# A change to a kernel

A Trainium2 kernel in Tile. Each change is traced through the code before it is run; then its result is given, and at the end why.

## The inputs

From the reference program:

~~~python
D_MODEL = 1024
BATCH = 1
SEQ = 512
DEPTH = 2
A_PATTERNS = ((128, 1), (512, 4), (2048, 16))
A_GROUPS = 3
A_HEADS = 8
A_HEAD_DIM = 64
A_WIDTH = A_HEADS * A_HEAD_DIM
A_BLOCK = 128
M_HEADS = 16
M_Q_LORA = 256
M_KV_LORA = 128
M_NOPE = 64
M_ROPE = 32
M_V = 64
M_WIDTH = M_HEADS * M_V
ROPE_THETA = 10000.0
Q_BLOCK = 128
REL_BUCKETS = 32
REL_MAX_DIST = 2048
N_BIAS_HEADS = A_GROUPS * A_HEADS
EPS = 1e-6
NEG_INF = -1e30
SPLIT_SIZES = (3 * A_GROUPS * A_WIDTH, A_WIDTH, M_Q_LORA, M_KV_LORA, M_ROPE, M_WIDTH, 2 * D_MODEL)
D_IN = sum(SPLIT_SIZES)
SPLIT_IDX = tuple(sum(SPLIT_SIZES[:i + 1]) for i in range(len(SPLIT_SIZES) - 1))
kernel_name = 'hybrid_dilated_mla_gated_block'
_drawn_inputs = setup_inputs
def setup_inputs(seed: int = 0) -> dict:
    key = jax.random.key(seed)
    ks = jax.random.split(key, 16)
    n = jax.random.normal
    f32 = jnp.float32
    x = n(ks[0], (BATCH, SEQ, D_MODEL), f32)
    c = n(ks[1], (BATCH, D_MODEL), f32)
    positions = jnp.broadcast_to(jnp.arange(SEQ, dtype=jnp.int32)[None], (BATCH, SEQ))
    w_ada = n(ks[2], (DEPTH, D_MODEL, 3 * D_MODEL), f32) * (0.5 * D_MODEL ** -0.5)
    b_ada = n(ks[3], (DEPTH, 3 * D_MODEL), f32) * 0.01
    norm_g = 1.0 + 0.01 * n(ks[4], (DEPTH, D_MODEL), f32)
    w_in = n(ks[5], (DEPTH, D_MODEL, D_IN), f32) * D_MODEL ** -0.5
    q_norm_g = 1.0 + 0.01 * n(ks[6], (DEPTH, M_Q_LORA), f32)
    w_uq = n(ks[7], (DEPTH, M_Q_LORA, M_HEADS * (M_NOPE + M_ROPE)), f32) * M_Q_LORA ** -0.5
    kv_norm_g = 1.0 + 0.01 * n(ks[8], (DEPTH, M_KV_LORA), f32)
    w_ukv = n(ks[9], (DEPTH, M_KV_LORA, M_HEADS * (M_NOPE + M_V)), f32) * M_KV_LORA ** -0.5
    w_out_a = n(ks[10], (DEPTH, A_WIDTH, D_MODEL), f32) * A_WIDTH ** -0.5
    w_out_b = n(ks[11], (DEPTH, M_WIDTH, D_MODEL), f32) * M_WIDTH ** -0.5
    w_o = n(ks[12], (DEPTH, D_MODEL, D_MODEL), f32) * D_MODEL ** -0.5
    rel_bias = n(ks[13], (REL_BUCKETS, N_BIAS_HEADS), f32) * 0.5
    final_norm_g = 1.0 + 0.01 * n(ks[14], (D_MODEL,), f32)
    return {'x': x, 'c': c, 'positions': positions, 'w_ada': w_ada, 'b_ada': b_ada, 'norm_g': norm_g,
            'w_in': w_in, 'q_norm_g': q_norm_g, 'w_uq': w_uq, 'kv_norm_g': kv_norm_g, 'w_ukv': w_ukv,
            'w_out_a': w_out_a, 'w_out_b': w_out_b, 'w_o': w_o, 'rel_bias': rel_bias, 'final_norm_g': final_norm_g}
def setup_inputs(seed=0):
    import zlib
    import numpy as np
    out = dict(_drawn_inputs(seed))
    spreads = {}
    factors = {'b_ada': 8.0,
     'norm_g': 8.0,
     'q_norm_g': 8.0,
     'w_uq': 2.794,
     'kv_norm_g': 8.0,
     'rel_bias': 4.104,
     'final_norm_g': 5.751}
    for name, (base, spread) in spreads.items():
        noise = np.random.default_rng([zlib.crc32(name.encode()), seed]).standard_normal(out[name].shape)
        drawn = base * np.exp(spread * noise) if base else spread * noise
        out[name] = __import__('jax').numpy.asarray(drawn.astype(out[name].dtype))
    for name, factor in factors.items():
        out[name] = (out[name] * factor).astype(out[name].dtype)
    return out
~~~

## The kernel

This version passes the check below.

~~~python
import math
from contextlib import ExitStack
import numpy as np
import concourse.bass as bass
import concourse.tile as tile
from concourse import mybir
from concourse._compat import with_exitstack
F32 = mybir.dt.float32
F32R = mybir.dt.float32r
I32 = mybir.dt.int32
AF = mybir.ActivationFunctionType
ALU = mybir.AluOpType
D = 1024
S = 512
DEPTH = 2
NT = 4
KC = 8
REL_BUCKETS = 32
REL_MAX_DIST = 2048
EPS = 1e-6
NEG = -1e30
MAGIC = 12582912.0
SA = 0.125
COL_Q, COL_K, COL_V = 0, 1536, 3072
COL_AZ = 4608
COL_CQ = 5120
COL_CKV = 5376
COL_KR = 5504
COL_MZ = 5536
COL_GATE = 6560
UW = 384
BW = UW + 512
INV_FREQ = [float.fromhex(t) for t in (
    '0x1.0000000000000p+0', '0x1.1feb340000000p-1', '0x1.43d1360000000p-2', '0x1.6c310e0000000p-3',
    '0x1.99999a0000000p-4', '0x1.ccab840000000p-5', '0x1.030dc60000000p-5', '0x1.235a720000000p-6',
    '0x1.47ae140000000p-7', '0x1.7089380000000p-8', '0x1.9e7c700000000p-9', '0x1.d22a500000000p-10',
    '0x1.0624de0000000p-10', '0x1.26d42c0000000p-11', '0x1.4b96c00000000p-12', '0x1.74eea60000000p-13')]
C_EYE, C_MASK, C_SEL, C_FREQ, C_SGN, C_W = 0, 128, 640, 768, 769, 770
def _t5_bucket(dist):
    exact = REL_BUCKETS // 2
    d = np.maximum(dist, 1).astype(np.float32)
    large = exact + (np.log(d / np.float32(exact)) / np.float32(math.log(REL_MAX_DIST / exact))
                     * np.float32(REL_BUCKETS - exact)).astype(np.int32)
    return np.where(dist < exact, dist, np.minimum(large, REL_BUCKETS - 1))
def _split12(v, n):
    out = []
    for _ in range(n - 1):
        m, e = math.frexp(v)
        p = math.ldexp(math.floor(m * 4096.0), e - 12)
        out.append(p)
        v -= p
    out.append(float(np.float32(v)))
    return out
def _consts():
    c = np.zeros((128, C_W), np.float32)
    c[:, C_EYE:C_EYE + 128] = np.eye(128, dtype=np.float32)
    tok = np.arange(128)
    c[:, C_MASK + 384:C_MASK + 512] = np.where(tok[None, :] <= tok[:, None], 0.0, NEG)
    r = np.arange(64)
    m = np.arange(128)
    c[:64, C_SEL:C_SEL + 128] = (r[:, None] % 32 == m[None, :] % 32)
    c[:64, C_FREQ] = np.array(INV_FREQ, np.float32)[r % 16]
    c[:64, C_SGN] = np.where((r >= 32) & (r < 48), -1.0, 1.0)
    oh = np.zeros((REL_BUCKETS, BW), np.float32)
    bm = np.zeros((24, BW), np.float32)
    for e in range(UW):
        j = 255 - e
        if 0 <= j <= 128:
            oh[_t5_bucket(np.array(j)), e] = 1.0
        else:
            bm[:, e] = NEG
    for g in (1, 2):
        for e in range(256):
            delta = 127 - e
            x = UW + 256 * (g - 1) + e
            if delta >= 0 and (g == 1 or delta % 4 == 0):
                oh[_t5_bucket(np.array(4 * delta)), x] = 1.0
            else:
                bm[:, x] = NEG
    return c, oh, bm
def f32(ap):
    return ap.bitcast(F32)
@with_exitstack
def trunk(ctx, tc, x, c, positions, w_ada, b_ada, norm_g, w_in, q_norm_g, w_uq, kv_norm_g, w_ukv,
          w_out_a, w_out_b, w_o, rel_bias, final_norm_g, cst, ohb, bmask, out):
    nc = tc.nc
    V, A, G, T = nc.vector, nc.scalar, nc.gpsimd, nc.tensor
    dma = nc.sync.dma_start
    cp = ctx.enter_context(tc.tile_pool(name="cp", bufs=1))
    sb = ctx.enter_context(tc.tile_pool(name="sb", bufs=1))
    dp = ctx.enter_context(tc.tile_pool(name="dp", bufs=1, space=bass.MemoryType.DRAM))
    ps = ctx.enter_context(tc.tile_pool(name="ps", bufs=1, space=bass.MemoryType.PSUM))
    BUFS = dict(hTh=8, hTl=8, stage=3, wh=3, wl=3, qh=4, ql=4, kh=4, kl=4, v=12, lat=6, p=8, ph=4, pl=4,
                pth=3, ptl=3, zs=2, yy=2, bias=3, acc=2, ahl=1)
    cnt = [0]
    def nm(s):
        cnt[0] += 1
        return f"{s}_{cnt[0]}"
    def t2(tag, dt=F32, shape=(128, 512)):
        return sb.tile(list(shape), dt, tag=tag, name=nm(tag), bufs=BUFS[tag])
    def small(shape, tag, bufs=2, dt=F32):
        return sb.tile(list(shape), dt, tag=tag, name=nm(tag), bufs=bufs)
    def bank(tag, dt=F32):
        return ps.tile([128, 512], dt, tag=tag, name=nm(tag), bufs=dict(pj=2, s=3, t=2, o=1)[tag])
    def mm(o, l, r, start, stop):
        T.matmul(o, l, r, start=start, stop=stop, skip_group_check=True)
    cs = cp.tile([128, C_W], F32, name="cs")
    dma(cs, cst)
    eye = cs[:, C_EYE:C_EYE + 128]
    mask = cs[:, C_MASK:C_MASK + 512]
    eye_r = cp.tile([128, 128], F32R, name="eye_r")
    V.tensor_copy(eye_r, eye)
    sel_r = cp.tile([64, 128], F32R, name="sel_r")
    V.tensor_copy(sel_r, cs[:64, C_SEL:C_SEL + 128])
    one_f = t2("acc", F32, (128, 128))
    V.memset(one_f, 1.0)
    one_r = cp.tile([128, 128], F32R, name="one_r")
    V.tensor_copy(one_r, one_f)
    one2 = one_r[:, 0:2]
    def col8(src, n):
        t = cp.tile([128, n], F32, name=nm("col"))
        dma(t, src.rearrange("(k p) -> p k", p=128))
        return t
    c_raw = col8(c[0], KC)
    cact = cp.tile([128, KC], F32, name="cact")
    A.activation(cact, c_raw, AF.Tanh, scale=0.5)
    V.tensor_scalar(cact, cact, 1.0, 0.5, ALU.add, ALU.mult)
    V.tensor_tensor(cact, cact, c_raw, ALU.mult)
    chl = cp.tile([128, KC, 2], F32R, name="chl")
    A.activation(chl[:, :, 0], cact, AF.Copy)
    V.tensor_tensor(chl[:, :, 1], cact, f32(chl[:, :, 0]), ALU.subtract)
    def split(dst_h, dst_l, src, lo=None):
        A.activation(dst_h, src, AF.Copy)
        (lo or G).tensor_tensor(dst_l, src, f32(dst_h), ALU.subtract)
    def load_w(src, nk, cols):
        st = sb.tile([128, 1024], F32, tag="stage", name=nm("stage"), bufs=BUFS["stage"])
        st = st[:, :nk * cols].rearrange("p (k c) -> p k c", k=nk)
        dma(st, src.rearrange("(k p) c -> p k c", p=128))
        return st
    def wpair(nk, cols):
        return tuple(sb.tile([128, 1024], F32R, tag=t, name=nm(t), bufs=BUFS[t])[:, :nk * cols]
                     .rearrange("p (k c) -> p k c", k=nk) for t in ("wh", "wl"))
    def wload(src, nk, cols):
        st = load_w(src, nk, cols)
        w = wpair(nk, cols)
        split(*w, st)
        return w
    def proj(o, w, rhs, nk, first=True):
        wh, wl = w
        for k in range(nk):
            xh, xl = rhs[k]
            mm(o, wh[:, k, :], xh, first and k == 0, False)
            mm(o, wl[:, k, :], xh, False, False)
            mm(o, wh[:, k, :], xl, False, k == nk - 1)
    def ada_cols(l, c0, dst, bcol, on_pe=False):
        st = load_w(w_ada[l][:, c0:c0 + 128], KC, 128)
        pj = bank("pj")
        if on_pe:
            wh, wl = wpair(KC, 128)
            split(wh, wl, st)
            for k in range(KC):
                mm(pj[:, 0:2], wh[:, k, :], chl[:, k, :], k == 0, False)
                mm(pj[:, 0:2], wl[:, k, :], chl[:, k, :], False, k == KC - 1)
            t = small([128, 2], "adt")
            V.tensor_copy(t, pj[:, 0:2])
            V.scalar_tensor_tensor(dst, t[:, 0:1], t[:, 1:2], bcol, ALU.add, ALU.add)
            return
        acc = t2("acc", F32, (128, 128))
        V.tensor_scalar(acc, st[:, 0, :], cact[:, 0:1], None, ALU.mult)
        for k in range(1, KC):
            V.scalar_tensor_tensor(acc, st[:, k, :], cact[:, k:k + 1], acc, ALU.mult, ALU.add)
        hl = t2("ahl", F32R, (128, 256))
        split(hl[:, :128], hl[:, 128:], acc)
        mm(pj[:, 0:2], hl[:, :128], one2, True, False)
        mm(pj[:, 0:2], hl[:, 128:], one2, False, True)
        V.tensor_tensor(dst, pj[:, 0:1], bcol, ALU.add)
    def rsqrt(v, n):
        vh = small([128, n], "rs_vh")
        V.tensor_scalar(vh, v, -0.5, None, ALU.mult)
        iy = small([128, n], "rs_i", dt=I32)
        V.tensor_scalar(iy, v.bitcast(I32), 1, None, ALU.arith_shift_right)
        y = small([128, n], "rs_y")
        V.tensor_scalar(y.bitcast(I32), iy, -1.0, float(0x5f3759df), ALU.mult, ALU.add)
        t = small([128, n], "rs_t")
        for _ in range(4):
            V.tensor_tensor(t, y, y, ALU.mult)
            V.tensor_tensor(t, t, vh, ALU.mult)
            V.scalar_tensor_tensor(y, t, 1.5, y, ALU.add, ALU.mult)
        return y
    def mean_sq_bc(tiles_groups, denoms):
        st = bank("pj")
        first = True
        ng = len(tiles_groups)
        for g, tiles in enumerate(tiles_groups):
            for i, xt in enumerate(tiles):
                sq = t2("p")
                V.tensor_tensor(sq, xt, xt, ALU.mult)
                sh, sl = t2("ph", F32R), t2("pl", F32R)
                split(sh, sl, sq)
                for t in range(NT):
                    o = st[:, 2 * (g * NT + t):2 * (g * NT + t) + 2]
                    mm(o, sh[:, 128 * t:128 * t + 128], one2, first, False)
                    mm(o, sl[:, 128 * t:128 * t + 128], one2, False, i == len(tiles) - 1)
                    first = False
        n = NT * ng
        v = small([128, n], "ms")
        for g in range(ng):
            V.tensor_scalar(v[:, g * NT:(g + 1) * NT],
                            st[:, 2 * g * NT:2 * (g + 1) * NT].rearrange("p (n t) -> p n t", t=2)[:, :, 0],
                            1.0 / denoms[g], EPS, ALU.mult, ALU.add)
        r = rsqrt(v, n)
        res = []
        for g in range(ng):
            bc = bank("pj")
            dh, dl = t2("ph", F32R), t2("pl", F32R)
            for t in range(NT):
                sl_ = slice(128 * t, 128 * t + 128)
                rc = r[:, g * NT + t:g * NT + t + 1]
                A.activation(dh[:, sl_], eye, AF.Copy, scale=rc)
                V.scalar_tensor_tensor(dl[:, sl_], eye, rc, f32(dh[:, sl_]), ALU.mult, ALU.subtract)
                mm(bc[:, sl_], one_r, dh[:, sl_], t == 0, False)
                mm(bc[:, sl_], one_r, dl[:, sl_], False, True)
            res.append(bc)
        return res
    def make_h(xT, Ac, Bc):
        bc, = mean_sq_bc([xT], [D])
        res = []
        for k in range(KC):
            u = t2("p")
            V.tensor_tensor(u, xT[k], bc, ALU.mult)
            hh, hl = t2("hTh", F32R), t2("hTl", F32R)
            A.activation(hh, u, AF.Identity, scale=Ac[:, k:k + 1], bias=Bc[:, k:k + 1])
            V.tensor_scalar(u, u, Ac[:, k:k + 1], Bc[:, k:k + 1], ALU.mult, ALU.add)
            G.tensor_tensor(hl, u, f32(hh), ALU.subtract)
            res.append((hh, hl))
        return res
    def ada_AB(l, first=False):
        ng = col8(norm_g[l], KC)
        bs = col8(b_ada[l][0:2 * D], 2 * KC)
        Ac = cp.tile([128, KC], F32, name=nm("Ac"))
        Bc = cp.tile([128, KC], F32, name=nm("Bc"))
        for i in range(KC):
            ada_cols(l, D + 128 * i, Ac[:, i:i + 1], bs[:, KC + i:KC + i + 1])
            V.scalar_tensor_tensor(Ac[:, i:i + 1], Ac[:, i:i + 1], 1.0, ng[:, i:i + 1], ALU.add, ALU.mult)
            ada_cols(l, 128 * i, Bc[:, i:i + 1], bs[:, i:i + 1], on_pe=first)
        return Ac, Bc
    def ada_gate(l):
        Gc = cp.tile([128, KC], F32, name=nm("Gc"))
        bs = col8(b_ada[l][2 * D:], KC)
        for i in range(KC):
            ada_cols(l, 2 * D + 128 * i, Gc[:, i:i + 1], bs[:, i:i + 1])
        V.tensor_scalar(Gc, Gc, 0.25, None, ALU.mult)
        return Gc
    XTAGS = ["qh", "ql", "kh", "kl"] * 2
    xT = [t2(t) for t in XTAGS]
    for t in range(NT):
        xs = sb.tile([128, 1024], F32, tag="stage", name=nm("stage"), bufs=BUFS["stage"])
        dma(xs, x[0, 128 * t:128 * t + 128, :])
        xh, xl = (a[:, 0, :] for a in wpair(1, D))
        split(xh, xl, xs)
        for k4 in range(2):
            pj = bank("pj")
            for i in range(4):
                k = 4 * k4 + i
                mm(pj[:, 128 * i:128 * i + 128], xh[:, 128 * k:128 * k + 128], eye_r, i == 0, False)
                mm(pj[:, 128 * i:128 * i + 128], xl[:, 128 * k:128 * k + 128], eye_r, False, True)
            for i in range(4):
                e = V.tensor_copy if i % 2 else A.copy
                e(xT[4 * k4 + i][:, 128 * t:128 * t + 128], pj[:, 128 * i:128 * i + 128])
    AB0 = ada_AB(0, True)
    bvec = dp.tile([24, BW], F32, name="bvec")
    btile = dp.tile([8, 128, 512], F32, name="btile")
    def build_bias():
        oh = sb.tile([128, 1024], F32, tag="stage", name=nm("stage"), bufs=BUFS["stage"])[:REL_BUCKETS, :BW]
        bm = sb.tile([128, 1024], F32, tag="stage", name=nm("stage"), bufs=BUFS["stage"])[:24, :BW]
        dma(oh, ohb)
        dma(bm, bmask)
        rb = cp.tile([REL_BUCKETS, 24], F32, name="rb")
        dma(rb, rel_bias)
        V.tensor_scalar(rb, rb, 1.0 / SA, None, ALU.mult)
        for c0 in range(0, BW, 512):
            n = min(512, BW - c0)
            pj = bank("pj")
            mm(pj[:24, :n], rb, oh[:, c0:c0 + n], True, True)
            V.tensor_tensor(bm[:, c0:c0 + n], bm[:, c0:c0 + n], pj[:24, :n], ALU.add)
        dma(bvec, bm)
        bv = bvec[:, :]
        for pq in range(4):
            src = bass.AP(tensor=bv.tensor, offset=bv.offset + 127 - pq, ap=[[BW, 8], [-4, 32], [1, 256]])
            dma(btile[:, 32 * pq:32 * pq + 32, 0:256], src)
        for g in (1, 2):
            src = bass.AP(tensor=bv.tensor, offset=bv.offset + 8 * g * BW + UW + 256 * (g - 1) + 127,
                          ap=[[BW, 8], [-1, 128], [1, 128]])
            dma(btile[:, :, 128 + 128 * g:256 + 128 * g], src)
    build_bias()
    TQe = cp.tile([128, 512], F32, name="TQe")
    TQo = cp.tile([128, 512], F32, name="TQo")
    def build_rope():
        pi_ = t2("yy", I32)
        dma(pi_[:64, :], positions[0:1, :].to_broadcast([64, S]))
        pos = t2("zs")[:64, :]
        V.tensor_copy(pos, pi_[:64, :])
        fr = cs[:64, C_FREQ:C_FREQ + 1]
        r = t2("yy")[:64, :]
        G.tensor_scalar(r, pos, fr, None, ALU.mult)
        e = t2("zs")[:64, :]
        k = t2("p")[:64, :]
        u = t2("p")[:64, :]
        big = _split12(2.0 * math.pi * 2048.0, 4)
        two = _split12(2.0 * math.pi, 4)
        G.memset(e, 0.0)
        for period, parts in ((2.0 * math.pi * 2048.0, big), (2.0 * math.pi, two)):
            G.tensor_scalar(k, r, 1.0 / period, None, ALU.mult)
            G.tensor_scalar(k, k, MAGIC, None, ALU.add)
            G.tensor_scalar(k, k, -MAGIC, None, ALU.add)
            for i, pt in enumerate(parts):
                G.tensor_scalar(u, k, -pt, None, ALU.mult)
                dst = r if i < 2 else e
                G.tensor_tensor(dst, dst, u, ALU.add)
        G.tensor_tensor(r, r, e, ALU.add)
        ab = t2("p")[:64, :]
        A.activation(ab[:32, :], r[:32, :], AF.Abs)
        V.tensor_scalar(ab[:32, :], ab[:32, :], -1.0, math.pi / 2, ALU.mult, ALU.add)
        lim = 3.1415925
        V.tensor_scalar(ab[32:64, :], r[32:64, :], lim, -lim, ALU.min, ALU.max)
        A.activation(TQo[:64, :], ab, AF.Sin, scale=cs[:64, C_SGN:C_SGN + 1])
        G.memset(TQo[64:128, :], 1.0)
        G.memset(TQe[0:64, :], 1.0)
        V.tensor_copy(TQe[64:128, :], TQo[0:64, :])
    build_rope()
    xd = dp.tile([KC, 128, 512], F32, name="xd")
    yd = dp.tile([12, 128, 512], F32, name="yd")
    def perm(ap, p):
        return ap.rearrange("d (t q a) -> d q t a", t=4, q=4)[:, p]
    def phase(ap, p):
        return ap.rearrange("d (i q) -> d q i", q=4)[:, p]
    def layer(l, xT, Ac, Bc, hooks):
        w = w_in[l]
        for k in range(KC):
            dma(xd[k], xT[k])
        hT = make_h(xT, Ac, Bc)
        xT.clear()
        def proj_tiles(col, cols, use):
            for i in range(cols // 128):
                wt = wload(w[:, col + 128 * i:col + 128 * i + 128], KC, 128)
                pj = bank("pj")
                proj(pj, wt, hT, KC)
                use(i, pj)
        def zgate(col):
            out_ = []
            def use(i, pj):
                z = t2("zs")
                A.activation(z, pj, AF.Tanh, scale=0.5)
                V.scalar_tensor_tensor(z, z, 1.0, pj, ALU.add, ALU.mult)
                out_.append(z)
            proj_tiles(col, 256, use)
            return out_
        def a_qk(j):
            res = []
            for g in range(3):
                pair = []
                for nm_, base in (("q", COL_Q), ("k", COL_K)):
                    col = base + 512 * g + 128 * j
                    wt = wload(w[:, col:col + 128], KC, 128)
                    pj = bank("pj")
                    proj(pj, wt, hT, KC)
                    h, lo = t2(nm_ + "h", F32R), t2(nm_ + "l", F32R)
                    src, dh, dl = pj, h, lo
                    if g > 0:
                        src = pj.rearrange("d (i q) -> d q i", q=4)
                        dh, dl = (a.rearrange("d (q i) -> d q i", q=4) for a in (h, lo))
                    elif nm_ == "q":
                        src = pj.rearrange("d (t a q) -> d t q a", t=4, q=4)
                        dh, dl = (a.rearrange("d (t q a) -> d t q a", t=4, q=4) for a in (h, lo))
                    A.activation(dh, src, AF.Copy)
                    V.tensor_tensor(dl, src, f32(dh), ALU.subtract)
                    pair.append((h, lo))
                res.append(pair)
            return res
        def v_evac(pj, n):
            v = t2("v", F32R)
            src = pj[:, :64 * n].rearrange("p (i e c) -> p i e c", e=2, c=64)
            b = v[:, :128 * n]
            hi = bass.AP(tensor=b.tensor, offset=b.offset, ap=[list(b.ap[0]), [256, n // 2], [192, 2], [1, 64]])
            lo0 = b[:, 64:128 * n]
            lo = bass.AP(tensor=b.tensor, offset=lo0.offset, ap=[list(b.ap[0]), [256, n // 2], [64, 2], [1, 64]])
            A.activation(hi, src, AF.Copy)
            V.tensor_tensor(lo, src, f32(hi), ALU.subtract)
            return v
        def a_v(half):
            res = []
            for g in range(3):
                col = COL_V + 512 * g + 256 * half
                ws = [wload(w[512 * i:512 * i + 512, col:col + 256], 4, 256) for i in range(2)]
                vt = []
                for t in range(NT):
                    pj = bank("pj")
                    o = pj[:, :256]
                    for k in range(KC):
                        xh, xl = hT[k]
                        wh, wl = ws[k // 4]
                        if g == 0:
                            ah, al = xh[:, 128 * t:128 * t + 128], xl[:, 128 * t:128 * t + 128]
                        else:
                            ah, al = phase(xh, t), phase(xl, t)
                        mm(o, ah, wh[:, k % 4, :], k == 0, False)
                        mm(o, al, wh[:, k % 4, :], False, False)
                        mm(o, ah, wl[:, k % 4, :], False, k == KC - 1)
                    vt.append(v_evac(pj, 4))
                res.append(vt)
            return res
        G0_BLOCKS = ((1, 0, 0, 256), (2, 0, 256, 256), (3, 1, 0, 256), (0, 1, 256, 128))
        def a_scores(j, e, qk, stat):
            r0 = slice(64 * e, 64 * e + 64)
            bt = t2("bias")
            dma(bt, btile[2 * j + e])
            m0, l0, m12, l12 = stat
            pieces = []
            def scores(o, g, qsl, ksl):
                (qh, ql), (kh, kl) = qk[g]
                mm(o, qsl(qh)[r0], ksl(kh)[r0], True, False)
                mm(o, qsl(qh)[r0], ksl(kl)[r0], False, False)
                mm(o, qsl(ql)[r0], ksl(kh)[r0], False, True)
            x0 = small([128, 4], "x0")
            x12 = small([128, 2, 4], "x12")
            nm0, nm12 = m0[:, e, :], m12[:, :, e, :]
            sp = [bank("s"), bank("s")]
            pp = [t2("p"), t2("p")]
            for qb, pc, c0, n in G0_BLOCKS:
                o = sp[pc][:, c0:c0 + n]
                k0 = 128 * (qb - 1) if n == 256 else 0
                scores(o, 0, lambda a: a[:, 128 * qb:128 * qb + 128], lambda a: a[:, k0:k0 + n])
                V.tensor_tensor_reduce(pp[pc][:, c0:c0 + n], o, bt[:, 256 - n:256], 1.0, -3e38,
                                       ALU.add, ALU.max, x0[:, qb:qb + 1])
            V.tensor_scalar(nm0, x0, -SA, None, ALU.mult)
            for qb, pc, c0, n in G0_BLOCKS:
                A.activation(pp[pc][:, c0:c0 + n], pp[pc][:, c0:c0 + n], AF.Exp, bias=nm0[:, qb:qb + 1],
                             scale=SA, accum_out=l0[:, e, qb:qb + 1])
            for g in (1, 2):
                o = bank("s")
                pt = t2("p")
                pp.append(pt)
                for p in range(4):
                    sl = slice(128 * p, 128 * p + 128)
                    scores(o[:, sl], g, lambda a: a[:, sl], lambda a: a[:, sl])
                    V.tensor_tensor_reduce(pt[:, sl], o[:, sl], bt[:, 128 + 128 * g:256 + 128 * g], 1.0, -3e38,
                                           ALU.add, ALU.max, x12[:, g - 1, p:p + 1])
                V.tensor_scalar(nm12[:, g - 1, :], x12[:, g - 1, :], -SA, None, ALU.mult)
                for p in range(4):
                    sl = slice(128 * p, 128 * p + 128)
                    A.activation(pt[:, sl], pt[:, sl], AF.Exp, bias=nm12[:, g - 1, p:p + 1],
                                 scale=SA, accum_out=l12[:, g - 1, e, p:p + 1])
            return pp
        def swap_blocks(dst, src, ns):
            for qb in range(4):
                for p in range(4):
                    G.tensor_copy(dst[32 * p:32 * p + 32, 0:ns, qb], src[32 * qb:32 * qb + 32, 0:ns, p])
        def a_factors(stat, e):
            m0_, l0_, m12_, l12_ = stat
            m0, l0 = m0_[:, e, :], l0_[:, e, :]
            m1, m2, l1, l2 = m12_[:, 0, e, :], m12_[:, 1, e, :], l12_[:, 0, e, :], l12_[:, 1, e, :]
            ml = small([128, 2, 4], "ml")
            V.tensor_tensor(ml[:, 0, :], m1, m2, ALU.min)
            ed = small([128, 2, 4], "ed")
            V.tensor_tensor(ed[:, 0, :], ml[:, 0, :], m1, ALU.subtract)
            V.tensor_tensor(ed[:, 1, :], ml[:, 0, :], m2, ALU.subtract)
            A.activation(ed, ed, AF.Exp)
            tl = small([128, 2, 4], "tl")
            V.tensor_tensor(tl, l12_[:, :, e, :], ed, ALU.mult)
            V.tensor_tensor(ml[:, 1, :], tl[:, 0, :], tl[:, 1, :], ALU.add)
            mn = small([128, 2, 4], "mn")
            swap_blocks(mn, ml, 2)
            M = small([128, 4], "M")
            V.tensor_tensor(M, m0, mn[:, 0, :], ALU.min)
            en = small([128, 2, 4], "en")
            V.tensor_tensor(en[:, 0, :], M, m0, ALU.subtract)
            V.tensor_tensor(en[:, 1, :], M, mn[:, 0, :], ALU.subtract)
            A.activation(en, en, AF.Exp)
            L = small([128, 2, 4], "L")
            V.tensor_tensor(L[:, 0, :], l0, en[:, 0, :], ALU.mult)
            V.tensor_tensor(L[:, 1, :], mn[:, 1, :], en[:, 1, :], ALU.mult)
            V.tensor_tensor(L[:, 0, :], L[:, 0, :], L[:, 1, :], ALU.add)
            V.reciprocal(L[:, 0, :], L[:, 0, :])
            f0 = small([128, 4], "f0")
            V.tensor_tensor(f0, en[:, 0, :], L[:, 0, :], ALU.mult)
            fn = small([128, 1, 4], "fn")
            V.tensor_tensor(fn[:, 0, :], en[:, 1, :], L[:, 0, :], ALU.mult)
            fp = small([128, 1, 4], "fp")
            swap_blocks(fp, fn, 1)
            f12 = small([128, 2, 4], "f12")
            V.tensor_tensor(f12[:, 0, :], ed[:, 0, :], fp[:, 0, :], ALU.mult)
            V.tensor_tensor(f12[:, 1, :], ed[:, 1, :], fp[:, 0, :], ALU.mult)
            return f0, f12
        evac_flip = [0]
        def evac(dst, src):
            evac_flip[0] ^= 1
            if evac_flip[0]:
                A.activation(dst, f32(src), AF.Copy)
            else:
                V.tensor_copy(dst, f32(src))
        def scaled_split(p, blocks):
            h, lo = t2("ph", F32R), t2("pl", F32R)
            for c0, n, f in blocks:
                sl = slice(c0, c0 + n)
                A.activation(h[:, sl], p[:, sl], AF.Copy, scale=f)
                V.scalar_tensor_tensor(lo[:, sl], p[:, sl], f, f32(h[:, sl]), ALU.mult, ALU.subtract)
            return h, lo
        def transposed(srcs):
            res = []
            n = 128 * len(srcs)
            for i, tag in enumerate(("pth", "ptl")):
                tp = bank("t", F32R)
                for b, s in enumerate(srcs):
                    T.transpose(tp[:, 128 * b:128 * b + 128], s[i], eye_r)
                pt = t2(tag, F32R)
                evac(pt[:, :n], tp[:, :n])
                res.append(pt)
            return res
        def cols(hl, c0):
            return tuple(a[:, c0:c0 + 128] for a in hl)
        def a_pv(e, pp, f0, f12, vt, hh):
            o = bank("o")
            vs = slice(128 * hh, 128 * hh + 128)
            def pv(osl, vtile, ptiles, c0, n, first, last):
                mm(osl, vtile[:, vs], ptiles[0][:, c0:c0 + n], first, False)
                mm(osl, vtile[:, vs], ptiles[1][:, c0:c0 + n], False, last)
            h0 = [scaled_split(pp[pc], [(c0, n, f0[:, qb:qb + 1]) for qb, pc_, c0, n in G0_BLOCKS if pc_ == pc])
                  for pc in range(2)]
            own = {0: cols(h0[1], 256), 1: cols(h0[0], 128), 2: cols(h0[0], 384), 3: cols(h0[1], 128)}
            prev = {1: cols(h0[0], 0), 2: cols(h0[0], 256), 3: cols(h0[1], 0)}
            pa = transposed([own[0], prev[1], own[1], prev[2]])
            pv(o[:, 0:256], vt[0][0], pa, 0, 256, True, False)
            pv(o[:, 128:384], vt[0][1], pa, 256, 256, False, False)
            pb = transposed([own[2], prev[3], own[3]])
            pv(o[:, 256:512], vt[0][2], pb, 0, 256, False, False)
            pv(o[:, 384:512], vt[0][3], pb, 256, 128, False, False)
            for g in (1, 2):
                hl = scaled_split(pp[1 + g], [(128 * p, 128, f12[:, g - 1, p:p + 1]) for p in range(4)])
                pt = transposed([cols(hl, 128 * p) for p in range(4)])
                for p in range(4):
                    pv(perm(o, p), vt[g][p], pt, 128 * p, 128, False, g == 2 and p == 3)
            return o
        def o_evac(y, e, o, reorder=False):
            d, r = (slice(0, 64), slice(64, 128)) if e == 0 else (slice(64, 128), slice(0, 64))
            yo, oa, ob = y[d, :], o[d, :], o[r, :]
            if reorder:
                yo = yo.rearrange("d (t a q) -> d t q a", t=4, q=4)
                oa, ob = (a.rearrange("d (t q a) -> d t q a", t=4, q=4) for a in (oa, ob))
            A.activation(yo, ob, AF.Copy)
            V.tensor_tensor(yo, oa, yo, ALU.add)
        def a_attn(j, qk, vt, z):
            stat = (small([128, 2, 4], "m0"), small([128, 2, 4], "l0"),
                    small([128, 2, 2, 4], "m12"), small([128, 2, 2, 4], "l12"))
            y = t2("yy")
            for e in range(2):
                pp = a_scores(j, e, qk, stat)
                f0, f12 = a_factors(stat, e)
                o = a_pv(e, pp, f0, f12, vt, 2 * (j % 2) + e)
                o_evac(y, e, o, True)
            G.tensor_tensor(y, y, z, ALU.mult)
            dma(yd[j], y)
        qk = a_qk(0)
        vt = a_v(0)
        z = zgate(COL_AZ)
        for j in range(4):
            a_attn(j, qk, vt, z[j % 2])
            if j < 3:
                qk = a_qk(j + 1)
            if j == 1:
                vt = a_v(1)
                z = zgate(COL_AZ + 256)
            hooks(f"a{j}")
        lat = []
        def lat_use(i, pj):
            t = t2("p")
            V.tensor_copy(t, pj)
            lat.append(t)
        proj_tiles(COL_CQ, 256, lat_use)
        proj_tiles(COL_CKV, 128, lat_use)
        gq = small([128, 2], "gq")
        dma(gq, q_norm_g[l].rearrange("(k p) -> p k", p=128))
        gkv = small([128, 1], "gkv")
        dma(gkv, kv_norm_g[l].rearrange("(k p) -> p k", p=128))
        bcs = mean_sq_bc([lat[0:2], lat[2:3]], [256, 128])
        latr = []
        for i in range(3):
            u = lat[i]
            V.scalar_tensor_tensor(u, u, gq[:, i:i + 1] if i < 2 else gkv, bcs[0 if i < 2 else 1], ALU.mult, ALU.mult)
            h, lo = t2("lat", F32R), t2("lat", F32R)
            split(h, lo, u)
            latr.append((h, lo))
        cqT, ckvT = latr[:2], latr[2:]
        st = load_w(w[:, COL_KR:COL_KR + 32], KC, 32)
        kwh, kwl = wpair(KC, 64)
        for d0, s0, n in ((0, 0, 32), (32, 16, 16), (48, 0, 16)):
            split(kwh[:, :, d0:d0 + n], kwl[:, :, d0:d0 + n], st[:, :, s0:s0 + n])
        pj = bank("pj")
        proj(pj[:64, :], (kwh, kwl), hT, KC)
        tk = t2("p")
        V.tensor_tensor(tk[:64, :], pj[:64, :], TQo[:64, :], ALU.mult)
        th, tl = t2("ph", F32R), t2("pl", F32R)
        split(th[:64, :], tl[:64, :], tk[:64, :])
        pj = bank("pj")
        mm(pj, sel_r, th[:64, :], True, False)
        mm(pj, sel_r, tl[:64, :], False, True)
        K = [(t2("kh", F32R), t2("kl", F32R)) for _ in range(4)]
        for e in range(4):
            d = slice(64, 128) if e % 2 == 0 else slice(0, 64)
            A.activation(K[e][0][d, :], pj[d, :], AF.Copy)
            V.tensor_tensor(K[e][1][d, :], pj[d, :], f32(K[e][0][d, :]), ALU.subtract)
        def m_weights(q):
            st = load_w(w_uq[l][:, 384 * q:384 * q + 384], 2, 384)
            uh, ul = (a[:, 0, :] for a in wpair(1, 1024))
            for k in range(2):
                sv = st[:, k, :].rearrange("p (i e c) -> p i e c", e=2, c=96)
                def put(off, pstep, s0, n):
                    dst = []
                    for ut in (uh, ul):
                        b = ut[:, 512 * k + off:]
                        dst.append(bass.AP(tensor=b.tensor, offset=b.offset, ap=[list(b.ap[0]), [256, 2], [pstep, 2], [1, n]]))
                    split(dst[0], dst[1], sv[:, :, :, s0:s0 + n])
                put(0, 192, 0, 64)
                put(64, 64, 64, 32)
                put(96, 64, 80, 16)
                put(112, 64, 64, 16)
            st2 = load_w(w_ukv[l][:, 512 * q:512 * q + 512], 1, 512)
            kh, kl = t2("bias", F32R), t2("bias", F32R)
            split(*(a.rearrange("p (s h c) -> p h s c", s=2, c=64) for a in (kh, kl)),
                  st2[:, 0, :].rearrange("p (h s c) -> p h s c", s=2, c=64))
            return uh, ul, kh, kl
        def m_v(kh, kl):
            vts = []
            ch, cl = ckvT[0]
            vh, vl = kh[:, 256:512], kl[:, 256:512]
            for t in range(NT):
                sl = slice(128 * t, 128 * t + 128)
                pj = bank("pj")
                o = pj[:, :256]
                mm(o, ch[:, sl], vh, True, False)
                mm(o, cl[:, sl], vh, False, False)
                mm(o, ch[:, sl], vl, False, True)
                vts.append(v_evac(pj, 4))
            return vts
        def m_k(i, kh, kl):
            ch, cl = ckvT[0]
            wh, wl = kh[:, 128 * i:128 * i + 128], kl[:, 128 * i:128 * i + 128]
            pj = bank("pj")
            mm(pj, wh, ch, True, False)
            mm(pj, wl, ch, False, False)
            mm(pj, wh, cl, False, True)
            for e in range(2):
                d = slice(0, 64) if e == 0 else slice(64, 128)
                kh_, kl_ = K[2 * i + e]
                A.activation(kh_[d, :], pj[d, :], AF.Copy)
                V.tensor_tensor(kl_[d, :], pj[d, :], f32(kh_[d, :]), ALU.subtract)
        def m_q(i, e, uh, ul):
            c0 = 256 * i + 128 * e
            pj = bank("pj")
            for k in range(2):
                xh, xl = cqT[k]
                a, b = uh[:, 512 * k + c0:512 * k + c0 + 128], ul[:, 512 * k + c0:512 * k + c0 + 128]
                mm(pj, a, xh, k == 0, False)
                mm(pj, b, xh, False, False)
                mm(pj, a, xl, False, k == 1)
            tq = t2("p")
            V.tensor_tensor(tq, pj, (TQe, TQo)[e], ALU.mult)
            h, lo = t2("qh", F32R), t2("ql", F32R)
            split(h, lo, tq)
            return h, lo
        M_BLOCKS = ((3, 0, 0), (2, 1, 0), (0, 1, 384), (1, 2, 0))
        MS = float(np.float32(96.0 ** -0.5))
        def m_head(q, vts, hh):
            qh, ql = q
            kh, kl = K[hh]
            m = small([128, 4], "mm")
            ls = small([128, 4], "ml_")
            nms = small([128, 4], "mn_")
            sp = [bank("s") for _ in range(3)]
            pp = [t2("p") for _ in range(3)]
            for qb, pc, c0 in M_BLOCKS:
                n = 128 * qb + 128
                o = sp[pc][:, c0:c0 + n]
                qs = slice(128 * qb, 128 * qb + 128)
                mm(o, qh[:, qs], kh[:, :n], True, False)
                mm(o, qh[:, qs], kl[:, :n], False, False)
                mm(o, ql[:, qs], kh[:, :n], False, True)
                pt = pp[pc][:, c0:c0 + n]
                V.tensor_tensor_reduce(pt, o, mask[:, 512 - n:512], 1.0, -3e38, ALU.add, ALU.max, m[:, qb:qb + 1])
                V.tensor_scalar(nms[:, qb:qb + 1], m[:, qb:qb + 1], -MS, None, ALU.mult)
                A.activation(pt, pt, AF.Exp, bias=nms[:, qb:qb + 1], scale=MS, accum_out=ls[:, qb:qb + 1])
            V.reciprocal(ls, ls)
            pcs = [scaled_split(pp[i], [(c0, 128 * qb + 128, ls[:, qb:qb + 1]) for qb, pc, c0 in M_BLOCKS if pc == i])
                   for i in range(3)]
            at = {qb: (pcs[pc], c0) for qb, pc, c0 in M_BLOCKS}
            o = bank("o")
            vs = slice(128 * hh, 128 * hh + 128)
            for kb in range(4):
                n = 512 - 128 * kb
                pt = transposed([cols(at[qb][0], at[qb][1] + 128 * kb) for qb in range(kb, 4)])
                mm(o[:, 128 * kb:], vts[kb][:, vs], pt[0][:, :n], kb == 0, False)
                mm(o[:, 128 * kb:], vts[kb][:, vs], pt[1][:, :n], False, kb == 3)
            return o
        for q in range(4):
            uh, ul, kh, kl = m_weights(q)
            vts = m_v(kh, kl)
            z = zgate(COL_MZ + 256 * q)
            for i in range(2):
                m_k(i, kh, kl)
                y = t2("yy")
                for e in range(2):
                    qt = m_q(i, e, uh, ul)
                    o = m_head(qt, vts, 2 * i + e)
                    o_evac(y, e, o)
                G.tensor_tensor(y, y, z[i], ALU.mult)
                dma(yd[4 + 2 * q + i], y)
            hooks(f"m{q}")
        tags = ["v"] * 12 + ["lat"] * 6 + ["qh", "ql", "kh", "kl"] + ["qh", "ql"]
        yr = []
        for i in range(12):
            y = t2("p")
            dma(y, yd[i])
            h, lo = t2(tags[2 * i], F32R), t2(tags[2 * i + 1], F32R)
            split(h, lo, y)
            yr.append((h, lo))
        yar, ymr = yr[:4], yr[4:]
        mr = []
        mtags = ["pth", "ptl"] * 3 + ["ph", "pl"] * 4 + ["p"] * 2
        for c2 in range(4):
            parts = []
            for gcol, wv, yv, tag in ((COL_GATE, w_out_a, yar, "zs"), (COL_GATE + D, w_out_b, ymr, "yy")):
                gs = []
                for i in range(2):
                    col = 256 * c2 + 128 * i
                    pj = bank("pj")
                    proj(pj, wload(w[:, gcol + col:gcol + col + 128], KC, 128), hT, KC)
                    g = t2(tag)
                    A.activation(g, pj, AF.Tanh, scale=0.5)
                    pj = bank("pj")
                    proj(pj, wload(wv[l][:, col:col + 128], len(yv), 128), yv, len(yv))
                    V.scalar_tensor_tensor(g, g, 1.0, pj, ALU.add, ALU.mult)
                    gs.append(g)
                parts.append(gs)
            for i in range(2):
                G.tensor_tensor(parts[0][i], parts[0][i], parts[1][i], ALU.add)
                ct = 2 * c2 + i
                h, lo = t2(mtags[2 * ct], F32R), t2(mtags[2 * ct + 1], F32R)
                split(h, lo, parts[0][i])
                mr.append((h, lo))
        xn = []
        Gc = hooks("gate")
        for ct in range(KC):
            xo = t2("bias")
            dma(xo, xd[ct])
            pj = bank("pj")
            proj(pj, wload(w_o[l][:, 128 * ct:128 * ct + 128], KC, 128), mr, KC)
            xt = t2(XTAGS[ct])
            V.scalar_tensor_tensor(xt, pj, Gc[:, ct:ct + 1], xo, ALU.mult, ALU.add)
            xn.append(xt)
        return xn
    ABs = {0: AB0}
    gates = {}
    for l in range(DEPTH):
        def hooks(where, l=l):
            if where == "a1":
                gates[l] = ada_gate(l)
            if where == "m1" and l + 1 < DEPTH:
                ABs[l + 1] = ada_AB(l + 1)
            if where == "gate":
                return gates[l]
        xT = layer(l, xT, ABs[l][0], ABs[l][1], hooks)
    gf = col8(final_norm_g, KC)
    bc, = mean_sq_bc([xT], [D])
    us = []
    ftags = ["v"] * 16
    for k in range(KC):
        u = t2("p")
        V.scalar_tensor_tensor(u, xT[k], gf[:, k:k + 1], bc, ALU.mult, ALU.mult)
        h, lo = t2("hTh", F32R), t2("hTl", F32R)
        split(h, lo, u)
        us.append((h, lo))
    for t in range(NT):
        for k4 in range(2):
            pj = bank("pj")
            for i in range(4):
                h, lo = us[4 * k4 + i]
                o = pj[:, 128 * i:128 * i + 128]
                mm(o, h[:, 128 * t:128 * t + 128], eye_r, i == 0, False)
                mm(o, lo[:, 128 * t:128 * t + 128], eye_r, False, True)
            ot = t2("p")
            V.tensor_copy(ot, pj)
            dma(out[0, 128 * t:128 * t + 128, 512 * k4:512 * k4 + 512], ot)
NAMES = ("x", "c", "positions", "w_ada", "b_ada", "norm_g", "w_in", "q_norm_g", "w_uq", "kv_norm_g", "w_ukv",
         "w_out_a", "w_out_b", "w_o", "rel_bias", "final_norm_g")
def kernel(**inputs):
    import concourse.bacc as bacc
    from concourse.bass_utils import run_bass_kernel_spmd
    cst, ohb, bm = _consts()
    feeds = {n: np.ascontiguousarray(inputs[n]) for n in NAMES}
    feeds.update(cst=cst, ohb=ohb, bmask=bm)
    nc = bacc.Bacc("TRN2", target_bir_lowering=False, num_devices=1)
    args = [nc.dram_tensor(f"in_{n}", a.shape, mybir.dt.from_np(a.dtype), kind="ExternalInput").ap()
            for n, a in feeds.items()]
    out = nc.dram_tensor("out_0", (1, S, D), F32, kind="ExternalOutput").ap()
    with tile.TileContext(nc) as tc:
        trunk(tc, *args, out)
    r = run_bass_kernel_spmd(nc, [{f"in_{n}": a for n, a in feeds.items()}], core_ids=[0])
    return r.results[0]["out_0"]
~~~

## The check

Each version is built for the chip and then run in the instruction-level simulator with its race detector on. The run must end, and the outputs must be finite and agree with the reference within bounds. A version can fail by a data race, a semaphore race, a deadlock, NaN or inf, wrong values, a read of memory that it has not written, or a refusal by the build. The simulator fills memory that was never written with NaN and refuses most reads of bytes that still belong to an earlier tile. Tile gives a tile its slot at its first write; tiles of one tag take their slots in the order in which the code first writes them, while other ready work may be reordered; a deadlock over slots is found when the kernel is built. The race detector takes semaphore waits and drains, with what follows from them, as order. Queue order serves between TensorE's matmuls and transposes, except in the row-tile case below; on another engine it does not order a compute instruction's write after an earlier compute instruction's read, whatever the distance. It also counts as data races, when nothing orders them, two engines on one PSUM bank and 32-partition quadrant, reads included; two matmuls from different row tiles of one tiling mode into one bank and quadrant; and two Pool instructions in which different Q7 cores both read or both write the same 16 partitions, the cores being counted from each operand's start partition. A wait on an engine's compute instruction covers its earlier compute instructions. Most reads of SBUF or PSUM bytes last written under another tensor's name are refused, padding included.

## Change 1, to the kernel above

~~~diff
--- before.py
+++ after.py
@@ -90,8 +90,8 @@
     sb = ctx.enter_context(tc.tile_pool(name="sb", bufs=1))
     dp = ctx.enter_context(tc.tile_pool(name="dp", bufs=1, space=bass.MemoryType.DRAM))
     ps = ctx.enter_context(tc.tile_pool(name="ps", bufs=1, space=bass.MemoryType.PSUM))
-    BUFS = dict(hTh=8, hTl=8, stage=3, wh=3, wl=3, qh=4, ql=4, kh=4, kl=4, v=12, lat=6, p=8, ph=4, pl=4,
-                pth=3, ptl=3, zs=2, yy=2, bias=3, acc=2, ahl=1)
+    BUFS = dict(hTh=8, hTl=8, stage=3, wh=3, wl=3, qh=4, ql=4, kh=4, kl=4, v=12, lat=6, p=8, ph=3, pl=3,
+                pth=3, ptl=3, zs=2, yy=2, gt=1, bias=3, acc=2, ahl=1)
     cnt = [0]
     def nm(s):
         cnt[0] += 1
@@ -302,7 +302,7 @@
         V.tensor_copy(pos, pi_[:64, :])
         fr = cs[:64, C_FREQ:C_FREQ + 1]
         r = t2("yy")[:64, :]
-        G.tensor_scalar(r, pos, fr, None, ALU.mult)
+        V.tensor_scalar(r, pos, fr, None, ALU.mult)
         e = t2("zs")[:64, :]
         k = t2("p")[:64, :]
         u = t2("p")[:64, :]
@@ -310,14 +310,14 @@
         two = _split12(2.0 * math.pi, 4)
         G.memset(e, 0.0)
         for period, parts in ((2.0 * math.pi * 2048.0, big), (2.0 * math.pi, two)):
-            G.tensor_scalar(k, r, 1.0 / period, None, ALU.mult)
-            G.tensor_scalar(k, k, MAGIC, None, ALU.add)
-            G.tensor_scalar(k, k, -MAGIC, None, ALU.add)
+            V.tensor_scalar(k, r, 1.0 / period, None, ALU.mult)
+            V.tensor_scalar(k, k, MAGIC, None, ALU.add)
+            V.tensor_scalar(k, k, -MAGIC, None, ALU.add)
             for i, pt in enumerate(parts):
-                G.tensor_scalar(u, k, -pt, None, ALU.mult)
+                V.tensor_scalar(u, k, -pt, None, ALU.mult)
                 dst = r if i < 2 else e
-                G.tensor_tensor(dst, dst, u, ALU.add)
-        G.tensor_tensor(r, r, e, ALU.add)
+                V.tensor_tensor(dst, dst, u, ALU.add)
+        V.tensor_tensor(r, r, e, ALU.add)
         ab = t2("p")[:64, :]
         A.activation(ab[:32, :], r[:32, :], AF.Abs)
         V.tensor_scalar(ab[:32, :], ab[:32, :], -1.0, math.pi / 2, ALU.mult, ALU.add)
@@ -327,9 +327,9 @@
         G.memset(TQo[64:128, :], 1.0)
         G.memset(TQe[0:64, :], 1.0)
         V.tensor_copy(TQe[64:128, :], TQo[0:64, :])
-    build_rope()
     xd = dp.tile([KC, 128, 512], F32, name="xd")
     yd = dp.tile([12, 128, 512], F32, name="yd")
+    gd = dp.tile([16, 128, 512], F32, name="gd")
     def perm(ap, p):
         return ap.rearrange("d (t q a) -> d q t a", t=4, q=4)[:, p]
     def phase(ap, p):
@@ -451,45 +451,44 @@
                     A.activation(pt[:, sl], pt[:, sl], AF.Exp, bias=nm12[:, g - 1, p:p + 1],
                                  scale=SA, accum_out=l12[:, g - 1, e, p:p + 1])
             return pp
-        def swap_blocks(dst, src, ns):
+        def swap_blocks(dst, src):
             for qb in range(4):
                 for p in range(4):
-                    G.tensor_copy(dst[32 * p:32 * p + 32, 0:ns, qb], src[32 * qb:32 * qb + 32, 0:ns, p])
-        def a_factors(stat, e):
-            m0_, l0_, m12_, l12_ = stat
-            m0, l0 = m0_[:, e, :], l0_[:, e, :]
-            m1, m2, l1, l2 = m12_[:, 0, e, :], m12_[:, 1, e, :], l12_[:, 0, e, :], l12_[:, 1, e, :]
-            ml = small([128, 2, 4], "ml")
-            V.tensor_tensor(ml[:, 0, :], m1, m2, ALU.min)
-            ed = small([128, 2, 4], "ed")
-            V.tensor_tensor(ed[:, 0, :], ml[:, 0, :], m1, ALU.subtract)
-            V.tensor_tensor(ed[:, 1, :], ml[:, 0, :], m2, ALU.subtract)
+                    V.tensor_copy(dst[32 * p:32 * p + 32, :, qb], src[32 * qb:32 * qb + 32, :, p])
+        def a_factors(stat):
+            m0, l0, m12, l12 = stat
+            ml = small([128, 4, 4], "ml")
+            mx, lx = ml[:, 0:2, :], ml[:, 2:4, :]
+            V.tensor_tensor(mx, m12[:, 0], m12[:, 1], ALU.min)
+            ed = small([128, 2, 2, 4], "ed")
+            V.tensor_tensor(ed[:, 0], mx, m12[:, 0], ALU.subtract)
+            V.tensor_tensor(ed[:, 1], mx, m12[:, 1], ALU.subtract)
             A.activation(ed, ed, AF.Exp)
-            tl = small([128, 2, 4], "tl")
-            V.tensor_tensor(tl, l12_[:, :, e, :], ed, ALU.mult)
-            V.tensor_tensor(ml[:, 1, :], tl[:, 0, :], tl[:, 1, :], ALU.add)
-            mn = small([128, 2, 4], "mn")
-            swap_blocks(mn, ml, 2)
-            M = small([128, 4], "M")
-            V.tensor_tensor(M, m0, mn[:, 0, :], ALU.min)
-            en = small([128, 2, 4], "en")
-            V.tensor_tensor(en[:, 0, :], M, m0, ALU.subtract)
-            V.tensor_tensor(en[:, 1, :], M, mn[:, 0, :], ALU.subtract)
+            tl = small([128, 2, 2, 4], "tl")
+            V.tensor_tensor(tl, l12, ed, ALU.mult)
+            V.tensor_tensor(lx, tl[:, 0], tl[:, 1], ALU.add)
+            mn = small([128, 4, 4], "mn")
+            swap_blocks(mn, ml)
+            M = small([128, 2, 4], "M")
+            V.tensor_tensor(M, m0, mn[:, 0:2, :], ALU.min)
+            en = small([128, 2, 2, 4], "en")
+            V.tensor_tensor(en[:, 0], M, m0, ALU.subtract)
+            V.tensor_tensor(en[:, 1], M, mn[:, 0:2, :], ALU.subtract)
             A.activation(en, en, AF.Exp)
-            L = small([128, 2, 4], "L")
-            V.tensor_tensor(L[:, 0, :], l0, en[:, 0, :], ALU.mult)
-            V.tensor_tensor(L[:, 1, :], mn[:, 1, :], en[:, 1, :], ALU.mult)
-            V.tensor_tensor(L[:, 0, :], L[:, 0, :], L[:, 1, :], ALU.add)
-            V.reciprocal(L[:, 0, :], L[:, 0, :])
-            f0 = small([128, 4], "f0")
-            V.tensor_tensor(f0, en[:, 0, :], L[:, 0, :], ALU.mult)
-            fn = small([128, 1, 4], "fn")
-            V.tensor_tensor(fn[:, 0, :], en[:, 1, :], L[:, 0, :], ALU.mult)
-            fp = small([128, 1, 4], "fp")
-            swap_blocks(fp, fn, 1)
-            f12 = small([128, 2, 4], "f12")
-            V.tensor_tensor(f12[:, 0, :], ed[:, 0, :], fp[:, 0, :], ALU.mult)
-            V.tensor_tensor(f12[:, 1, :], ed[:, 1, :], fp[:, 0, :], ALU.mult)
+            L = small([128, 2, 2, 4], "L")
+            V.tensor_tensor(L[:, 0], l0, en[:, 0], ALU.mult)
+            V.tensor_tensor(L[:, 1], mn[:, 2:4, :], en[:, 1], ALU.mult)
+            V.tensor_tensor(L[:, 0], L[:, 0], L[:, 1], ALU.add)
+            V.reciprocal(L[:, 0], L[:, 0])
+            fn = small([128, 2, 4], "fn")
+            V.tensor_tensor(fn, en[:, 1], L[:, 0], ALU.mult)
+            fp = small([128, 2, 4], "fp")
+            swap_blocks(fp, fn)
+            f0 = small([128, 2, 4], "f0")
+            V.tensor_tensor(f0, en[:, 0], L[:, 0], ALU.mult)
+            f12 = small([128, 2, 2, 4], "f12")
+            V.tensor_tensor(f12[:, 0], ed[:, 0], fp, ALU.mult)
+            V.tensor_tensor(f12[:, 1], ed[:, 1], fp, ALU.mult)
             return f0, f12
         evac_flip = [0]
         def evac(dst, src):
@@ -552,10 +551,10 @@
             stat = (small([128, 2, 4], "m0"), small([128, 2, 4], "l0"),
                     small([128, 2, 2, 4], "m12"), small([128, 2, 2, 4], "l12"))
             y = t2("yy")
+            pps = [a_scores(j, e, qk, stat) for e in range(2)]
+            f0, f12 = a_factors(stat)
             for e in range(2):
-                pp = a_scores(j, e, qk, stat)
-                f0, f12 = a_factors(stat, e)
-                o = a_pv(e, pp, f0, f12, vt, 2 * (j % 2) + e)
+                o = a_pv(e, pps[e], f0[:, e], f12[:, :, e], vt, 2 * (j % 2) + e)
                 o_evac(y, e, o, True)
             G.tensor_tensor(y, y, z, ALU.mult)
             dma(yd[j], y)
@@ -714,6 +713,13 @@
                 G.tensor_tensor(y, y, z[i], ALU.mult)
                 dma(yd[4 + 2 * q + i], y)
             hooks(f"m{q}")
+        for ct in range(16):
+            col = COL_GATE + 128 * (ct // 2) + D * (ct % 2)
+            pj = bank("pj")
+            proj(pj, wload(w[:, col:col + 128], KC, 128), hT, KC)
+            g = t2("gt")
+            A.activation(g, pj, AF.Tanh, scale=0.5)
+            dma(gd[ct], g)
         tags = ["v"] * 12 + ["lat"] * 6 + ["qh", "ql", "kh", "kl"] + ["qh", "ql"]
         yr = []
         for i in range(12):
@@ -724,17 +730,15 @@
             yr.append((h, lo))
         yar, ymr = yr[:4], yr[4:]
         mr = []
-        mtags = ["pth", "ptl"] * 3 + ["ph", "pl"] * 4 + ["p"] * 2
+        mtags = ["pth", "ptl"] * 3 + ["ph", "pl"] * 3 + ["p"] * 4
         for c2 in range(4):
             parts = []
-            for gcol, wv, yv, tag in ((COL_GATE, w_out_a, yar, "zs"), (COL_GATE + D, w_out_b, ymr, "yy")):
+            for a, wv, yv, tag in ((0, w_out_a, yar, "zs"), (1, w_out_b, ymr, "yy")):
                 gs = []
                 for i in range(2):
                     col = 256 * c2 + 128 * i
-                    pj = bank("pj")
-                    proj(pj, wload(w[:, gcol + col:gcol + col + 128], KC, 128), hT, KC)
                     g = t2(tag)
-                    A.activation(g, pj, AF.Tanh, scale=0.5)
+                    dma(g, gd[2 * (2 * c2 + i) + a])
                     pj = bank("pj")
                     proj(pj, wload(wv[l][:, col:col + 128], len(yv), 128), yv, len(yv))
                     V.scalar_tensor_tensor(g, g, 1.0, pj, ALU.add, ALU.mult)
@@ -761,6 +765,8 @@
     gates = {}
     for l in range(DEPTH):
         def hooks(where, l=l):
+            if where == "a0" and l == 0:
+                build_rope()
             if where == "a1":
                 gates[l] = ada_gate(l)
             if where == "m1" and l + 1 < DEPTH:
~~~

### Trace

1. Hunks in order.
 - `BUFS`: ph and pl go from 4 to 3; tag gt=1 is new.
 - `build_rope`: range reduction moves from G to V; the memsets stay on G.
 - The top-level `build_rope()` call goes; DRAM tile `gd` [16,128,512] is new.
 - `swap_blocks` moves from G to V; `a_factors` handles both e at once, with wider small tiles.
 - `a_attn`: both `a_scores` come before the factors, so eight p tiles live together.
 - A gate loop before the yr loads fills `gd` through gt; the merge loop reloads it into zs and yy.
 - `mtags`: three ph/pl pairs and four p.
 - `hooks`: `build_rope()` at "a0", layer 0.

2. ph=3. `m_head` builds `pcs` from three `scaled_split` calls, all alive until the last `transposed`: exactly three. The next head's first split waits for those transposes, which need only t, pth and ptl. `a_pv` holds `h0[0]` and `h0[1]`, takes a third for g=1, and g=2 takes a slot freed after `pb = transposed(...)`, earlier in the code. `mean_sq_bc` and the kr code hold one pair at a time. Nothing starves.

3. `mtags` = 6+6+4 = 16 entries. Index 14,15 for ct=7 gives p,p; ct=6 also p,p; ct=3..5 give ph,pl. Three pth, three ptl, three ph, three pl and four of eight p are held until the last `w_o` projection. In that span no other p, ph or pl tile is written: the y loads precede, and the next `make_h` or final norm follows. It fits.

4. p with both heads. `a_scores` creates two p tiles, then one per g: 4. e=0 and e=1 make 8 of 8. Does anything first-written between them and their release need p? `a_factors` uses small tags; `a_pv` uses ph, pl, pth, ptl. No ninth tile is needed. For j=1, the first tile takes a slot freed by j=0 or by the rope. `x0` and `x12` have two buffers each, bt takes two of three bias slots. The count closes exactly at the limit.

5. PSUM tag s and row tiles. e=0 scores contract over rows 0-63, e=1 over 64-127, now without a PV stage between. Could a row-64 matmul enter a bank with a row-0 matmul unordered? e=0 uses three slots plus a reuse; the first e=1 tile gets a slot only after the earlier tile's V `tensor_tensor_reduce` has read it, and that V read waited on the row-0 matmul. The semaphore chain PE→V→PE orders them. The PSUM page says collisions are per bank and quadrant; different banks are harmless.

6. `a_factors` shapes. `m12` is [128, g, e, 4]; `m12[:, 0]` is [128,2,4], as is `mx`. `ed` and `l12` are [128,2,2,4]. `lx` fills `ml[:,2:4]`, `mx` fills `ml[:,0:2]`, so all four rows are written before the swap. Swap trip qb=0,p=0 writes `mn[0:32,:,0]` from `ml[0:32,:,0]`; qb=1,p=2 writes `mn[64:96,:,1]` from `ml[32:64,:,2]`; qb=3,p=3 is last. Sixteen copies cover every partition and column, the same mapping as before. `mn[:,0:2]` is m and `mn[:,2:4]` is l, matching their uses. `f0[:, e]` is [128,4] and `f12[:, :, e]` is [128,2,4], as `a_pv` indexes them. Each stat row is written for both e before use.

7. V in the swap. Each copy has one input, so the Vector hang of the Trainium skill (two SBUF inputs starting in different quadrants) has no A here. The tensor ops around it start at partition 0 throughout. V crossing quadrants already appears as `V.tensor_copy(TQe[64:128, :], TQo[0:64, :])`, and the encoding has separate input and output starts. Removing Pool copies also removes cross-core Pool pairs. V-to-V dependencies are Tile's to synchronise.

8. Rope arithmetic. `V.tensor_scalar(k, k, MAGIC, ...)` and its inverse remain separate instructions, each storing fp32, so rounding to an integer survives; the page gives V fp32 compute. `fr` and `pos` start at partition 0. `r`, `u`, `e` are fp32 SBUF. The values hold.

9. Rope at "a0": zs. `z = zgate(COL_AZ)` fills both slots; z[0] is released after j=0's `G.tensor_tensor(y, y, z, ...)`, z[1] is wanted by j=1, after the hook. `pos` takes z[0]'s slot. Does `e` need z[1]'s? `pos` has its last read at `V.tensor_scalar(r, pos, fr, ...)`, which does not need `e`. Slots are handed out from a free pool, so `e` takes the slot `pos` left, and z[1] stays. With fixed rotation `e` would wait for z[1], whose reader needs p tiles ordered after `ab`, which needs `e`: a cycle. That would be a build deadlock, so this place rests on the free pool.

10. Rope at "a0": yy and p. Order y0, pi_, r, y1. y0 leaves after its store; pi_ after the `pos` copy; so r and y1 find slots. `k`, `u`, `ab` take p slots released by `a_pv` of j=0. Nothing they wait on lies in j=1.

11. TQe and TQo first reads. They are cp tiles visible in closure; halves are written by `A.activation(TQo[:64...])`, two memsets and the copy. First reads are the kr product and `m_q` of layer 0, after all four j. Layer 1 reuses them. Written before read.

12. gd. Write: ct ↔ column `128*(ct//2) + D*(ct%2)`. Read index `2*(2*c2+i)+a`: c2=0,i=0,a=0 → 0; c2=1,i=1,a=1 → 7, column 384+D, which equals 256+128+D; c2=3,i=1,a=1 → 15, ending at 6560+1920+128 = 8608 = D_IN. All 16 rows are written before reading, in each layer; layer 1's overwrite after layer 0's reads is a tracked dependency on one tile. gt=1 is freed by its DMA. hT is alive for the loop, and `yr` tags do not touch it.

13. Reloaded g tiles. zs holds two and yy two per c2, released by the G add and the split; m-phase z and y are done by then. The `V.scalar_tensor_tensor(g, g, 1.0, pj, ...)` form is unchanged with one PSUM input. pj loses a use, which cannot block.

14. Space. gt adds 2 KiB per partition, ph and pl give back 4 KiB, the wider small tiles add a few hundred bytes. The total shrinks.

15. Weighing. No wrong index, unwritten byte or unordered pair was found. The riskiest access is `G.memset(e, 0.0)` into a zs slot while z[1] lives; it is closed by `V.tensor_scalar(r, pos, fr, None, ALU.mult)`, the last read of `pos`. Next is the exact eight of p. The forecast is a pass, with a slot deadlock as the main remaining risk.

Verdict before the run: it passes the check (chance of passing: 77 in 100).

### Result

The version passed the check.

## Why change 1 passed

A near version deadlocked:

~~~text
DeadlockException: Deadlock detected!
Tile bias_602_3423 (needed by I-3424, InstDMACopy from kernel.py::416) is waiting for a slot of tag 'bias' of pool 'sb' (bufs=3); all of that tag's slots are held by bias_272_1561, bias_392_2181, bias_403_2256.
Tile p_282_1614 (needed by I-1618, InstCustomDveAnt from kernel.py::446) is waiting for a slot of tag 'p' of pool 'sb' (bufs=7); all of that tag's slots are held by p_266_1492, p_267_1493, p_269_1516, p_271_1539, p_277_1567, p_278_1568, p_280_1591.
Tile s_399_2210 (needed by I-2212, InstMatmult from kernel.py::106) is waiting for a slot of tag 's' of pool 'ps' (bufs=3); all of that tag's slots are held by s_281_1613, s_395_2185, s_396_2186.
[cut]
~~~

From that version to this one:

~~~diff
--- before.py
+++ after.py
@@ -91,5 +91,5 @@
     dp = ctx.enter_context(tc.tile_pool(name="dp", bufs=1, space=bass.MemoryType.DRAM))
     ps = ctx.enter_context(tc.tile_pool(name="ps", bufs=1, space=bass.MemoryType.PSUM))
-    BUFS = dict(hTh=8, hTl=8, stage=3, wh=3, wl=3, qh=4, ql=4, kh=4, kl=4, v=12, lat=6, p=7, ph=4, pl=4,
+    BUFS = dict(hTh=8, hTl=8, stage=3, wh=3, wl=3, qh=4, ql=4, kh=4, kl=4, v=12, lat=6, p=8, ph=3, pl=3,
                 pth=3, ptl=3, zs=2, yy=2, gt=1, bias=3, acc=2, ahl=1)
     cnt = [0]
@@ -731,5 +731,5 @@
         yar, ymr = yr[:4], yr[4:]
         mr = []
-        mtags = ["pth", "ptl"] * 3 + ["ph", "pl"] * 4 + ["p"] * 2
+        mtags = ["pth", "ptl"] * 3 + ["ph", "pl"] * 3 + ["p"] * 4
         for c2 in range(4):
             parts = []
~~~

The tightest place is `pps = [a_scores(j, e, qk, stat) for e in range(2)]`. Each `a_scores` makes two p tiles in `pp = [t2("p"), t2("p")]` and one more for each of g=1 and g=2, so the two heads make eight. Their last reader is `scaled_split` in `a_pv`. That needs `f0` and `f12` from the single `a_factors(stat)`, which reads both heads' row maxima and sums, the last from the eighth tile. No p slot can return before the eighth tile exists. `p=8` is therefore the exact minimum.

The near version had `p=7`. Its message shows it: p_282 has no slot, and seven tiles are held, p_266 to p_271 (four, the first head by their order) and p_277, p_278, p_280 (three of the second). p_282 is thus the second head's g=2 tile, needed by a Vector instruction, which fits `V.tensor_tensor_reduce`. s_281 stays held because that instruction would read it; the bias and s waits likely follow from this.

The rule comes from the message and the code: a slot returns only after its tile's last reader. The kernel before the change also had `p=8`, but ran `a_factors` and `a_pv` within each head, so only four tiles had to coexist. The simulator pass settles nothing about a chip.

The trace in hindsight. The forecast was right. Step 4 decided it: eight p tiles live, no ninth needed before `a_pv`; the near run, stuck at seven, agrees with that count. Step 15 ranks the zs slot for `e` above it, but the printed failure lies in p.

Step 11 is false in "First reads are the kr product and `m_q`": the first read of `TQo` is `V.tensor_copy(TQe[64:128, :], TQo[0:64, :])`, after its `A.activation` write, so the closure stands.

The pass settles the doubt in step 9: the zs order with `pos`, `e` and z[1] builds. Fixed rotation itself was not run. The counts in steps 2, 3, 12 and 14 recompute correctly. Step 2 is false in "all alive until the last `transposed`": with `range(kb, 4)` the pair that holds qb=1 is last read at kb=1 and the pair that holds qb=2 and qb=0 at kb=2, so only the pair of qb=3 lasts to kb=3. All three are read at kb=0, so the count of three stands.

To carry over. When a change moves a joint reduction between the producers and the consumers of several loop trips, count every tile that must live until that reduction ends and compare the count with the tag's `bufs`, here eight p tiles against `p=8`.
